# A change to a kernel

A Trainium2 kernel in raw Bass. Each change is traced through the code before it is run; then its result is given, and at the end why.

## The inputs

From the reference program:

~~~python
D_MODEL = 1024
BATCH = 1
SEQ = 256
DEPTH = 2
CTX_LEN = 256
GRID_W = 64
EPS = 1e-6
N_MOD = 6
HEAD_DIM = 64
ATTN_WIDTH = D_MODEL // 2
N_HEADS = ATTN_WIDTH // HEAD_DIM
N_KV_HEADS = 2
Q_PER_KV = N_HEADS // N_KV_HEADS
ROPE_THETA = 10000.0
ATTN_BLOCK = 128
SSD_WIDTH = D_MODEL - ATTN_WIDTH
SSD_HEAD_DIM = 64
SSD_HEADS = SSD_WIDTH // SSD_HEAD_DIM
SSD_GROUPS = 2
HEADS_PER_GROUP = SSD_HEADS // SSD_GROUPS
D_STATE = 128
CONV_WIDTH = 5
SSD_CHUNK = 128
D_FF = -(-8 * D_MODEL // (3 * 256)) * 256
Q_DIM = N_HEADS * HEAD_DIM
KV_DIM = N_KV_HEADS * HEAD_DIM
BC_DIM = SSD_GROUPS * D_STATE
XBC_DIM = SSD_WIDTH + 2 * BC_DIM
IN_DIM = Q_DIM + 2 * KV_DIM + SSD_WIDTH + XBC_DIM + SSD_HEADS
IN_SPLITS = (Q_DIM, Q_DIM + KV_DIM, Q_DIM + 2 * KV_DIM, Q_DIM + 2 * KV_DIM + SSD_WIDTH,
             Q_DIM + 2 * KV_DIM + SSD_WIDTH + XBC_DIM)
N_HEADS_2 = D_MODEL // HEAD_DIM
N_KV_HEADS_2 = 4
GROUP = N_HEADS_2 // N_KV_HEADS_2
RMS_EPS = 1e-6
NEG_INF = -1e30
def setup_inputs(seed=0):
    out = dict(first_inputs(seed))
    for name, value in second_inputs(seed + 1).items():
        if name != "x":
            out[name + "_2"] = value
    return out
def setup_inputs(seed=0):
    import zlib
    import numpy as np
    out = dict(_drawn_inputs(seed))
    spreads = {}
    factors = {'q_norm': 8.0,
     'k_norm': 8.0,
     'conv_b': 3.399,
     'd_skip': 2.742,
     'attn_gain_2': 3.714,
     'b_ada_2': 3.697,
     'kv_gain_2': 8.0,
     'b_kv_ada_2': 8.0,
     'cmp_pe_k_2': 5.642}
    for name, (base, spread) in spreads.items():
        noise = np.random.default_rng([zlib.crc32(name.encode()), seed]).standard_normal(out[name].shape)
        drawn = base * np.exp(spread * noise) if base else spread * noise
        out[name] = jnp.asarray(drawn.astype(out[name].dtype))
    for name, factor in factors.items():
        out[name] = (out[name] * factor).astype(out[name].dtype)
    return out
~~~

## The kernel

This version passes the check below. Parts that the changes do not touch are left out, as marked.

~~~python
import math
import numpy as np
import concourse.bass as bass
from concourse import mybir
F32 = mybir.dt.float32
I32 = mybir.dt.int32
U32 = mybir.dt.uint32
F32R = mybir.dt.float32r
ALU = mybir.AluOpType
ACT = mybir.ActivationFunctionType
AX = mybir.AxisListType.X
P = 128
D = 1024
KD = D // P
# ... lines 15 to 19 left out
HD = 64
LAT, CTX = 0, 1
# ... lines 22 to 25 left out
NCMP, CMPL, CMPS = 15, 32, 16
FCOL = 256
# ... lines 28 to 32 left out
class Engine:
    def __init__(self, nc, engine, name):
        self.e, self.sem, self.n, self.met = engine, nc.alloc_semaphore(name), 0, {}
    def now(self):
        return (self.sem, self.n)
    def wait(self, *marks):
        for sem, value in marks:
            if value > self.met.get(sem.name, 0):
                self.e.wait_ge(sem, value)
                self.met[sem.name] = value
# ... lines 43 to 45 left out
    def put(self, f, *a, after=(), **k):
        self.wait(*after)
        return self.free(f, *a, **k)
# ... lines 49 to 54 left out
        self.ap, self.sem, self.n, self.reader = ap, nc.alloc_semaphore(name), 0, None
# ... lines 56 to 81 left out
def build(nc, i, out):
    sp = Engine(nc, nc.sync, "s_sp")
    pe = Engine(nc, nc.tensor, "s_pe")
    ve = Engine(nc, nc.vector, "s_ve")
    ac = Engine(nc, nc.scalar, "s_ac")
# ... lines 87 to 96 left out
    def one_pass(ap):
        return bass.AP(tensor=views[ap.tensor.name], offset=ap.offset, ap=ap.ap)
# ... lines 99 to 120 left out
    psum = nc.alloc_psum_tensor("psum", [P, 8, 512], F32)
# ... lines 122 to 137 left out
    par, late = [0], [0]
# ... lines 139 to 149 left out
            const[name] = sb("c_" + name, list(arrays[name].reshape(P, -1).shape))
# ... lines 151 to 202 left out
    def meet():
        marks = [e.now() for e in (pe, ve, ac)]
        for e in (pe, ve, ac):
            e.wait(*marks)
    def bank_for_pe(b):
        pe.wait(*bank_free[b])
        return psum[:, b, :]
    def read_by(b, *marks):
        bank_free[b] = list(marks)
    def keep_busy(b, n):
        bk = bank_for_pe(b)
        for _ in range(n):
            t.matmul(bk[:, 0:256], ident[:], bc(ident[:], 1, 2), start=True, stop=True)
# ... lines 216 to 243 left out
            row_of[name] = nc.dram_tensor("rows_" + name, (m, 6 * D), F32).ap()
    stored, known_cols = {}, {}
    mod_tiles = [(job, j) for job in jobs[:2] for j in range(job[3])]
    slot_at, ahead, allow_ahead, last_half = {}, [0], [True], [None]
    FIRST, MB = 8, 7
# ... lines 249 to 291 left out
    def modulations():
        load_bias(0)
        fresh = True
        for q, ((name, w, b, nt, first, m, gs), j) in enumerate(mod_tiles):
# ... lines 296 to 298 left out
            for k in range(KD):
# ... lines 300 to 306 left out
                for g in range(4):
                    mm = t.matmul(psum[32 * g:32 * g + 32, MB, :], cs[:, k, :], slot.ap[:, g * 512:(g + 1) * 512],
                                  start=fresh, stop=ends, tile_position=(0, 32 * g))
                mm.then_inc(pe.sem, 1)
# ... lines 311 to 368 left out
        bk = bank_for_pe(6)
# ... lines 370 to 401 left out
    def load_columns(job, *parts):
        for which, tile, at_ in parts:
# ... lines 404 to 406 left out
            ve.wait(known_cols[job, tile])
            ac.wait(known_cols[job, tile])
# ... lines 409 to 434 left out
        ac.op(a.activation, dst, m_, ACT.Sqrt, after=[ve.now()])
        ve.op(v.reciprocal, dst, dst, after=[ac.now()])
# ... lines 437 to 441 left out
    def products3(out_, hi, lo, w_hi, w_lo, start, stop):
        hi, lo, w_hi, w_lo = (one_pass(z) for z in (hi, lo, w_hi, w_lo))
        t.matmul(out_, hi, w_hi, start=start, stop=False)
        t.matmul(out_, hi, w_lo, start=False, stop=False)
        return t.matmul(out_, lo, w_hi, start=False, stop=stop)
    def high(hi, src):
        return v.tensor_copy(one_pass(hi), src)
    def low(lo, src, hi):
# ... lines 450 to 491 left out
    def meet4():
        marks = [e.now() for e in (pe, ve, ac, po)]
        for e in (pe, ve, ac, po):
            e.wait(*marks)
    def x_tile(t4):
        return x[:, CTX if t4 < 2 else LAT, t4 % 2, :]
    TB = 4
    xhi = at("xhi", 0, 4096)[:].rearrange("p (k q) -> p k q", k=KD)
    xlo = at("xlo", 4096, 4096)[:].rearrange("p (k q) -> p k q", k=KD)
# ... lines 501 to 533 left out
        ac.op(a.activation, dst, m_, ACT.Sqrt, after=[ve.now()])
        ve.op(v.reciprocal, dst, dst, after=[ac.now()])
# ... lines 536 to 580 left out
        which, c = {0: (0, 1), 1: (0, 0), 3: (1, 1), 4: (1, 0)}.get(b, (None, None))
# ... lines 582 to 606 left out
        ve.op(v.reciprocal, dst, dst, after=[rooted])
# ... lines 608 to 610 left out
    def squares(tt, halves, scrap, done, which=(0, 1)):
        parts, marks = st[:, 18 + 8 * tt:20 + 8 * tt], []
# ... lines 613 to 615 left out
    def onward(s, tt, rows_, done, squared, gain, temp, sets, banks, ready, freed=(), t0=0, busy=0):
# ... lines 617 to 642 left out
        for half in range(2):
# ... lines 644 to 650 left out
        late, turned = [], {}
        def lower(keep):
            while len(late) > keep:
                lo_, hi_, r_, w_, last = late.pop(0)
                mark = ve.put(low, lo_, lo_, hi_, after=[r_])
                if last:
                    ready[w_, t0 + tt] = mark
        for which, hi, lo in sets:
            c_ = cols_for[which]
            lower(0)
            for half in range(2):
                b, engine = banks[half], (ve, ac)[half]
                if which == sets[0][0]:
                    bk = bank_for_pe(b)
                    if half == 0:
                        keep_busy(b, busy)
# ... lines 667 to 669 left out
                bk, ks = psum[:, b, :], slice(4 * half, 4 * half + 4)
                for k in range(4):
                    kk_ = 4 * half + k
                    scale, shift = c_[:, s, 0, kk_:kk_ + 1], c_[:, s, 1, kk_:kk_ + 1]
                    if half:
                        ac.put(a.activation, lo[:, kk_], bk[:, k * P:(k + 1) * P], ACT.Identity, scale=scale, bias=shift,
# ... lines 676 to 681 left out
                if hi is None:
                    ready.setdefault((which, t0 + tt), []).append(engine.now())
                else:
                    rounded = ac.put(a.activation, one_pass(hi[:, ks]), lo[:, ks], ACT.Copy, after=[engine.now()])
                    late.append((lo[:, ks], hi[:, ks], rounded, which, half == 1))
                    lower(1)
                yield ("half", "late")[half]
        lower(0)
    def modulated(s, tt, temp, normed, which, hi, lo, banks, ready, t0, busy):
        c_, bks, halves, turned = cols_for[which], [], [slice(4 * half, 4 * half + 4) for half in range(2)], {}
        for half, b in enumerate(banks):
            bks.append(bank_for_pe(b))
            if half == 0:
                keep_busy(b, busy)
# ... lines 696 to 698 left out
        for k in range(4, KD):
            of_act = ac.put(a.activation, lo[:, k], bks[1][:, (k - 4) * P:(k - 3) * P], ACT.Identity, scale=c_[:, s, 0, k:k + 1],
                            bias=c_[:, s, 1, k:k + 1], after=[turned[1]])
        read_by(banks[1], of_act)
        second = ac.put(a.activation, one_pass(hi[:, halves[1]]), lo[:, halves[1]], ACT.Copy, after=[of_act])
        yield "half"
        for k in range(4):
            of_dve = ve.put(v.tensor_scalar, lo[:, k], bks[0][:, k * P:(k + 1) * P], c_[:, s, 0, k:k + 1], c_[:, s, 1, k:k + 1],
                            ALU.mult, ALU.add, after=[turned[0]])
        read_by(banks[0], of_dve)
        first = ac.put(a.activation, one_pass(hi[:, halves[0]]), lo[:, halves[0]], ACT.Copy, after=[of_dve])
        ve.put(low, lo[:, halves[1]], lo[:, halves[1]], hi[:, halves[1]], after=[second])
        yield "late"
        ready[which, t0 + tt] = ve.put(low, lo[:, halves[0]], lo[:, halves[0]], hi[:, halves[0]], after=[first])
    def finish_off(chain):
        for _ in chain:
            pass
# ... lines 716 to 723 left out
    class Line:
# ... lines 725 to 734 left out
        def fetch_w(self, n):
# ... lines 736 to 738 left out
            late = w_late[w_slots.index(slot)]
            if slot.reader:
                sp.wait(slot.reader)
            tile, marks = slot.ap[:].rearrange("p (k c n) -> p k c n", k=KD, c=2), []
            for half, s_ in enumerate((slot, late)):
                ks = slice(4 * half, 4 * half + 4)
                for c in range(2):
                    nc.sync.dma_start(tile[:, ks, c, :], self.gv[c][:, ks, i_ * FCOL:(i_ + 1) * FCOL]).then_inc(s_.sem, 16)
                    s_.n += 16
                marks.append((s_.sem, s_.n))
            self.w_there[n] = marks
# ... lines 750 to 760 left out
        def high_w(self, n, half):
            if n < self.n:
                hi, raw = self.part(n, half)
                self.high[n, half] = ac.put(a.activation, one_pass(hi), raw, ACT.Copy,
                                            after=[self.w_there[n][half]] + ([self.hi_free] if self.hi_free else []) +
                                            ([self.up_[n - 2, 1]] if n >= 2 else []))
        def low_w(self, n, half):
            if n < self.n:
                hi, raw = self.part(n, half)
                self.w_low[n, half] = ve.put(low, raw, raw, hi, after=[self.high[n, half]])
        def d_hi(self, n):
            return ld_hi[1 if n == self.n - 1 else 0]
        def high_d(self, n):
            free = [s.reader for s in dot_slots] if n == self.n - 1 else [self.down_[n - 1] if n else self.up_[0, 1]]
            self.high[n] = ac.put(a.activation, one_pass(self.d_hi(n)[:]), d_slots[n % 2].ap[:], ACT.Copy,
                                  after=[self.d_there[n]] + free)
        def low_d(self, n):
            raw = d_slots[n % 2].ap[:]
            self.d_low[n] = ve.put(low, raw, raw, self.d_hi(n)[:], after=[self.high[n]])
        def up(self, n, tt):
            xh, xl, ready = self.streams[n // self.per]
            bk, q = bank_for_pe(4 + tt), slice(tt * P, (tt + 1) * P)
            if n == 0:
                keep_busy(4 + tt, self.busy[tt])
            hi, raw = self.hi_of(n), self.slots[n % 2].ap
            pe.wait(ready(tt))
            for k in range(KD):
                pe.wait(self.w_low[n, k // 4])
                cols = slice(k * 512, (k + 1) * 512)
                mm = products3(bk, xh[:, k, q], xl[:, k, q], hi[:, cols], raw[:, cols], k == 0, k == KD - 1)
            mm.then_inc(pe.sem, 1)
# ... lines 792 to 802 left out
        def turn(self, n, tt):
            bk = bank_for_pe(6)
# ... lines 805 to 807 left out
        def split_h(self, n, tt):
            src = psum[:, 6, 0:256].rearrange("p (k q) -> p k q", k=2)
            hi, lo = (z[:, n % 2, :, tt * P:(tt + 1) * P] for z in (lhT, lhl))
            rounded = ve.put(high, hi, src, after=[self.turn_[n, tt]] + ([self.down_[n - 2]] if n >= 2 else []))
            self.h_split[n, tt] = ve.put(low, lo, src, hi, after=[rounded])
            read_by(6, self.h_split[n, tt])
        def downs(self, n, tts, groups=range(4)):
            first, last = n % self.per == 0, n % self.per == self.per - 1
            pe.wait(self.d_low[n])
            for tt in tts:
                pe.wait(self.h_split[n, tt])
                q = slice(tt * P, (tt + 1) * P)
                for k, h in [(g // 2, g % 2) for g in groups]:
# ... lines 821 to 824 left out
                    mm = products3(bk, lhT[:, n % 2, k, q], lhl[:, n % 2, k, q], self.d_hi(n)[:, cols], d_slots[n % 2].ap[:, cols],
                                   first and k == 0, last and k == 1)
                mm.then_inc(pe.sem, 1)
# ... lines 828 to 832 left out
        def run(self, streams, side, fetch_next, split_next, last_chain, waiting=None, root_first=False):
# ... lines 834 to 837 left out
            def beside(n):
                if side and n >= not_yet[0]:
                    r = next(side, "over")
                    not_yet[0] = r if isinstance(r, int) else 0
                    beside_busy[0] = r != "over" and not not_yet[0]
            def condition(n, long):
# ... lines 844 to 847 left out
                elif n < end - 1 and (long or not beside_busy[0]):
# ... lines 849 to 854 left out
            for n in range(self.n):
                self.up(n, 0)
                if n == 0 and waiting:
                    finish_off(waiting)
# ... lines 859 to 902 left out
            if side:
                finish_off(side)
# ... lines 905 to 926 left out
            self.split_h(end, 1)
            self.downs(end - 1, (1,), range(3, 4))
            to(chains[0], "late" if root_first else "turn")
            self.downs(end, (1,))
            fetch_next(2)
            return chains[0], last_chain(1, self.summed[p_, 1])
    def norm_ahead(ask):
        ss = st[:, 0:4]
        for t4 in range(TB):
# ... lines 936 to 941 stand in the diff
                po.wait(pe.now())
                lates.append(ask_late_params())
            q, xb = slice(t4 * P, (t4 + 1) * P), xnb[:, t4 % 2]
            scaled = ac.op(a.activation, xb, x_tile(t4), ACT.Copy, scale=ss[:, t4:t4 + 1],
                           after=[known] + ([turned[t4 - 2]] if t4 >= 2 else []))
            for half in range(2):
                b = 2 * (t4 % 2) + half
                bk = bank_for_pe(b)
# ... lines 950 to 977 stand in the diff
        w = i["w_in"][l].rearrange("(p k) n -> p k n", k=KD)
        first = 0 if l == 0 else 2
        X0_, X1_, Q_, KV, Z_ = range(5)
        spans = [(XBC0, 512), (XBC0 + 512, 512), (Q0, 512), (K0, 256), (Z0, 512)]
        order = [X0_, X1_, Q_, KV, Z_] if l == 0 else [KV, X0_, X1_, Q_, Z_]
        x_there = {}
        tile_of, landed, split_of, slot_of_tile = {}, {}, {}, {}
        def fetch_tile(j):
# ... lines 986 to 988 left out
            late = w_late[w_slots.index(slot)]
# ... lines 990 to 992 left out
            for half, s in enumerate((slot, late)):
                ks = slice(4 * half, 4 * half + 4)
                nc.sync.dma_start(tile[:, ks, 0:n], w[:, ks, c:c + n]).then_inc(s.sem, 16)
                s.n += 16
                if j == KV:
                    nc.sync.dma_start(tile[:, ks, 256:264], w[:, ks, DT0:IN1]).then_inc(s.sem, 16)
                    s.n += 16
            tile_of[j], slot_of_tile[j], landed[j] = tile, slot, [(slot.sem, slot.n), (late.sem, late.n)]
        def hi_of_tile(j):
            width = 264 if j == KV else spans[j][1]
            return whi[order.index(j) % 2][:, 0:KD * width].rearrange("p (k n) -> p k n", k=KD)
        def split_tile(j):
            split_of[j] = []
            hi, tile = hi_of_tile(j), tile_of[j]
            for half in range(2):
# ... lines 1008 to 1018 stand in the diff
            acc = cacc[:, blk % 2, s0:2]
            ve.put(v.tensor_scalar, acc, xbcT[:, blk, s0:2, 0:T], convp[:, l, blk, 0:1], None, ALU.mult,
                   after=[evac[blk], ve.now()] + ([silu_of[blk - 2]] if blk >= 2 else []))
            for j in range(1, 5):
                ve.op(v.scalar_tensor_tensor, acc, xbcT[:, blk, s0:2, j:j + T], convp[:, l, blk, j:j + 1], acc,
                      ALU.mult, ALU.add)
            silu_of[blk] = ac.put(a.activation, xbcT[:, blk, s0:2, 2:258], acc, ACT.Silu, bias=convp[:, l, blk, 5:6],
                                  after=[ve.now()])
        def turn_x(t4):
            s, c0, b_ = t4 // 2, 2 + (t4 % 2) * P, 4 + t4 % 3
            bk = bank_for_pe(b_)
# ... lines 1030 to 1032 left out
            read_by(b_, ac.put(a.activation, xtok[:, t4, :], bk, ACT.Copy, after=[turned]))
        def turn_b(s):
            b_ = 5 + s
            bk = bank_for_pe(b_)
# ... lines 1037 to 1040 left out
            read_by(b_, ac.put(a.activation, btok[:, 2 * s:2 * s + 2, :], bk.rearrange("p (t n) -> p t n", t=2), ACT.Copy,
                              after=[turned]))
        k_buffers = (krot, kdup) if l == 0 else (krot1, kdup1)
        nq = 8 * (TB - first)
        q4 = qd[:, first:TB, :].rearrange("p t (h f) -> p t h f", f=HD)
# ... lines 1046 to 1050 left out
        def root_q():
            ac.wait(*[qs[p_] for p_ in range(first, TB)], ve.now())
            squared = ac.op(a.activation, sq.rearrange("p (t n) -> p t n", n=512), qd[:, first:TB, :], ACT.Square)
            qs["reduced"] = ve.op(v.tensor_reduce, qss, sq.rearrange("p (h f) -> p h f", f=HD), AX, ALU.add, after=[squared])
            rstd_in(qss, qtmp, HD)
        def weigh_q():
            ve.op(v.tensor_tensor, q4, q4, bc(qss.rearrange("p (t h) -> p t h", h=8), 3, HD), ALU.mult)
            ve.op(v.tensor_tensor, q4, q4, bc(bc(qkn[:, l, 0, :], 1, 8), 1, TB - first), ALU.mult)
# ... lines 1059 to 1064 left out
        def norm_k():
            k4 = kvd[:, :, 0:128].rearrange("p t (g f) -> p t g f", f=HD)
            krot, kdup = k_buffers
            sk = krot.rearrange("p (t g f) -> p t g f", t=TB, g=2)
            kss, ktmp = few[:, 64:72], few[:, 72:80]
            ve.op(v.tensor_tensor, sk, k4, k4, ALU.mult, after=[ks_[p_] for p_ in range(TB)] + [pe.now(), silu_of[6], silu_of[7]])
# ... lines 1071 to 1073 left out
            ve.op(v.tensor_tensor, k4, k4, bc(bc(qkn[:, l, 1, :], 1, 2), 1, TB), ALU.mult)
# ... lines 1075 to 1077 left out
        def turn_k():
            for g in range(2):
                bk = bank_for_pe(4 + g)
                pe.wait(ks_["dup"])
                for t4 in range(TB):
                    turned = pe.free(t.transpose, bk[:, t4 * P:(t4 + 1) * P], k_buffers[1][:, t4, g].rearrange("p a f -> p (a f)"),
                                     ident[:])
                read_by(4 + g, ac.put(a.activation, kT[:, g, :], bk, ACT.Copy, after=[turned]))
        def step_sizes():
            xx, e_, u_, ln, m_, dt, dtA, sp_ = (dts[:, n] for n in range(8))
            for d in range(2):
                ve.op(v.tensor_tensor, xx[:, d], kvd[:, :, 256:264], bc(dtp[:, l, 0, d, :], 1, TB), ALU.add,
                      after=[ks_[p_] for p_ in range(TB)])
# ... lines 1091 to 1104 left out
            for d in range(2):
                ve.op(v.tensor_tensor, dtA[:, d], dt[:, d], bc(dtp[:, l, 1, d, :], 1, TB), ALU.mult)
        def sink(j, p_, b, n, done):
            src = psum[:, b, 0:n]
            if j < 2:
                s0 = 1 if l == 1 and j == X1_ and p_ >= 2 else 0
                blk = 4 * j + p_
                evac[blk] = ac.put(a.activation, xbcT[:, blk, s0:2, 2:258],
                                   psum[:, b, s0 * T:512].rearrange("p (s q) -> p s q", q=T), ACT.Copy, after=[done])
                read_by(b, evac[blk])
            elif j == Q_:
                qs[p_] = ve.put(v.tensor_copy, qd[:, p_, :], src, after=[done])
                read_by(b, qs[p_])
            elif j == KV:
                ks_[p_] = ve.put(v.tensor_copy, kvd[:, p_, :], src, after=[done])
                read_by(b, ks_[p_])
            else:
                read_by(b, ac.put(a.activation, zs[:, p_, :], src, ACT.Silu, after=[done, qs["reduced"]]))
        def between(j, p_):
            if l == 0:
                first_layer(j, p_)
            else:
                second_layer(j, p_)
        def first_layer(j, p_):
# ... lines 1129 to 1138 stand in the diff
                    split_tile(Q_)
                conv(4 + p_)
            elif j == Q_:
                if p_ == 0:
                    rotations()
                if p_ == 2:
                    split_tile(KV)
                    turn_x(0)
                    turn_x(1)
# ... lines 1148 to 1150 left out
            elif j == KV:
# ... lines 1152 to 1155 left out
                if p_ == 1:
                    split_tile(Z_)
# ... lines 1158 to 1170 left out
        def second_layer(j, p_):
# ... lines 1172 to 1174 left out
            elif j == X0_:
                if p_ == 1:
                    split_tile(X1_)
                conv(p_)
            elif j == X1_:
# ... lines 1180 to 1186 left out
                conv(4 + p_)
            elif j == Q_:
                if p_ == 2:
                    split_tile(Z_)
# ... lines 1191 to 1197 left out
                if p_ == 2:
                    turn_k()
                    turn_rope(qd[:, 2:4, :].rearrange("p t (h f) -> p t h f", f=HD), qrot, 8)
        if l == 1:
            yield fetch_tile, split_tile, x_there
        for c0 in (0, 258):
            ve.put(v.memset, xbcT[:, :, :, c0:c0 + 2], 0.0, after=[pe.now()])
        if l == 0:
# ... lines 1206 to 1217 stand in the diff
            n = spans[j][1]
            width = 264 if j == KV else n
            hi, tile = hi_of_tile(j), tile_of[j]
            b = nb % 4
            if l == 1 and j == KV:
                b = (4, 5, 6, 4)[p_]
            else:
# ... lines 1225 to 1238 stand in the diff
                    c0 = T if l == 1 and j == 1 and p_ >= 2 else 0
                    mm = products3(bk[:, c0:512], hi[:, k, q], tile[:, k, q], xhi[:, k, c0:512], xlo[:, k, c0:512],
                                   k == 0, k == KD - 1)
                else:
                    mm = products3(bk[:, 0:width], xhi[:, k, q], xlo[:, k, q], hi[:, k, :], tile[:, k, :],
                                   k == 0, k == KD - 1)
            mm.then_inc(pe.sem, 1)
            pe.n += 1
            sink(j, p_, b, width, pe.now())
        for n, j in enumerate(order):
            start = first if j in (Q_, Z_) else 0
            for p_ in range(start, TB):
# ... lines 1251 to 1257 stand in the diff
                        fetch_tile(order[n + 2])
                if p_ != start:
                    fill(2)
                between(j, p_)
    smx = few[:, 0:8].rearrange("p (a m) -> p a m", a=2)
    smsum = few[:, 8:24].rearrange("p (a h) -> p a h", a=2)
    def turn_q(first):
        for t4 in range(first, TB):
            b = t4 % 4
            bk = bank_for_pe(b)
# ... lines 1268 to 1271 left out
            else:
                read_by(b, ac.put(a.activation, qT[:, t4], bk.rearrange("p (j q) -> p j q", j=4), ACT.Copy, after=[turned]))
        pe.wait(ve.now(), ac.now())
    def attend(first, cat4, scan_over):
# ... lines 1276 to 1278 left out
        exp_of, turned, copied, pv_of, outs, ready = {}, {}, {}, {}, {}, {}
        def scores(u):
# ... lines 1281 to 1283 left out
            for jj in range(nj):
                for par_ in range(2):
                    rows_ = slice(HD * par_, HD * par_ + HD)
                    qk = pe.free(t.matmul, psum[:, par_, jj * nk:(jj + 1) * nk], qT[rows_, t4, h0 // 2 + jj, :],
                                 kT[rows_, g, 0:nk], start=True, stop=True)
# ... lines 1289 to 1292 left out
        def exponents(u):
# ... lines 1294 to 1297 left out
            for m_ in range(2 * nj):
                par_, jj = divmod(m_, nj)
                h = h0 + 2 * jj + par_
                exp_of[u] = ac.put(a.activation, Pj[:, buf, m_ * nk:(m_ + 1) * nk], bk[:, m_, :], ACT.Exp,
                                   bias=mx[:, m_:m_ + 1], scale=0.125, accum_out=smsum[:, t4 % 2, h:h + 1])
            for b in range(2):
                read_by(b, exp_of[u])
        def turn(u, half):
            buf = u % 2
            b2 = (MB if mod_over else 4 if scan_over else 2) if half else 2
            bk = bank_for_pe(b2)
# ... lines 1309 to 1313 left out
            if half == 0:
                copied[u, half] = ac.put(a.activation, dst, bk, ACT.Copy, after=free)
# ... lines 1316 to 1318 left out
        def values(u, half):
            t4, h0, nk = units[u]
            nj, g, buf, nb = 512 // nk, h0 // 4, u % 2, nk // P
# ... lines 1322 to 1324 left out
            for jj in range(nj):
                h, m_ = h0 + 2 * jj + half, half * nj + jj
                for kb in range(nb):
                    c0 = (m_ * nb + kb) * P
                    mm = t.matmul(psum[:, 3, h * HD:(h + 1) * HD], PTj[:, buf, c0:c0 + P],
                                  kvd[:, kb, 128 + g * HD:128 + (g + 1) * HD], start=(kb == 0), stop=(kb == nb - 1))
            if half == 0:
                return
            mm.then_inc(pe.sem, 1)
# ... lines 1334 to 1356 left out
    def scan(l, first, cat4):
# ... lines 1358 to 1361 left out
        bk = bank_for_pe(6)
# ... lines 1363 to 1368 left out
        ac.put(a.activation, dte, dte, ACT.Exp, after=[ve.now()])
# ... lines 1370 to 1372 left out
        for n in range(first // 2, 2):
            bk = bank_for_pe(4 + n)
# ... lines 1375 to 1379 left out
            kept = ac.put(a.activation, smat[:, 2 * n:2 * n + 2], bk.rearrange("p (t g q) -> p t g q", t=2, g=2), ACT.Copy,
# ... lines 1381 to 1389 left out
        for n, (d, t4) in enumerate(chain):
# ... lines 1391 to 1394 left out
            bk = bank_for_pe(b)
# ... lines 1396 to 1410 left out
        for t4 in range(first, TB):
# ... lines 1412 to 1423 left out
            for d in range(2):
# ... lines 1425 to 1428 left out
                pair = psum[:, 4:6, :].rearrange("p b (h q) -> p (b h) q", q=P)
                ve.put(v.tensor_tensor, dec[:, d], pair, bc(acum[:, d, t4, :], 2, P), ALU.subtract,
# ... lines 1431 to 1459 left out
            o = bank_for_pe(6)
            pe.wait(masked, fed)
            for h in range(8):
                for d in range(2):
                    mm = t.matmul(o[:, h * HD:(h + 1) * HD], dec[:, d, h, :], xdt[:, d, h * HD:(h + 1) * HD],
                                  start=(d == 0), stop=(d == 1))
            mm.then_inc(pe.sem, 1)
# ... lines 1467 to 1477 left out
        ve.op(v.reciprocal, root, root, after=[rooted])
# ... lines 1479 to 1482 left out
        for t4 in range(first, TB):
# ... lines 1484 to 1488 left out
    def joint_mix(l):
        first = 0 if l == 0 else 2
        if l == 1:
            keep_busy(4, 8)
        meet4()
        keep = w_slots[(ring["w"] + 1) % 2]
        cat4 = keep.ap[:].rearrange("p (t n) -> p t n", t=TB)
# ... lines 1496 to 1500 left out
        while halves:
            for g in list(halves):
                if n % 3 == 2 and g is not halves[0]:
                    continue
                if next(g, "end") == "end":
                    halves.remove(g)
                    scan_over.append(g)
# ... lines 1508 to 1510 left out
    def joint_out_fetch(l, j):
        w = i["w_out"][l].rearrange("(p k) n -> p k n", k=KD)
        slot = w_slot()
        late = w_late[w_slots.index(slot)]
# ... lines 1515 to 1517 left out
        for half, s in enumerate((slot, late)):
            ks = slice(4 * half, 4 * half + 4)
            nc.sync.dma_start(tile[:, ks, :], w[:, ks, j * 512:(j + 1) * 512]).then_inc(s.sem, 16)
            s.n += 16
        return slot, tile, [(slot.sem, slot.n), (late.sem, late.n)]
    def joint_out(l, cat4, keep, fetched, line, ready):
# ... lines 1524 to 1526 left out
        parts, landed = {0: [], 1: []}, {0: [], 1: []}
        def fetch_part(half):
# ... lines 1529 to 1534 left out
            parts[1].append(part)
            landed[1].append((s.sem, s.n))
# ... lines 1537 to 1541 left out
        parts[0], landed[0] = [tile0[:, 0:4], tile0[:, 4:8]], landed0
        w_low, cat_split, done = {}, {}, {}
        def high_part(j, half):
            ks = slice(4 * half, 4 * half + 4)
            return ac.put(a.activation, one_pass(his[j][:, ks]), parts[j][half], ACT.Copy, after=[landed[j][half]])
        def low_part(j, half, rounded):
            ks = slice(4 * half, 4 * half + 4)
            w_low[j, half] = ve.put(low, parts[j][half], parts[j][half], his[j][:, ks], after=[rounded])
        def split(j, half):
            low_part(j, half, high_part(j, half))
        def turn_cat(t4):
            for half in range(2):
# ... lines 1554 to 1559 left out
                rounded = ac.put(a.activation, one_pass(xhi[part]), src, ACT.Copy, after=[turned])
                cat_split[t4] = ve.put(low, xlo[part], src, xhi[part], after=[rounded])
                read_by(b, cat_split[t4])
        def piece(j, t4, between=None):
# ... lines 1564 to 1568 left out
            for k in range(KD):
# ... lines 1570 to 1572 left out
                mm = products3(bk, xhi[:, k, q], xlo[:, k, q], his[j][:, k, :], parts[j][k // 4][:, k % 4, :], k == 0, k == KD - 1)
            mm.then_inc(pe.sem, 1)
# ... lines 1575 to 1586 left out
        def from_banks(s, tt, gain, sets, ready_, t0=0, early=(), busy=0):
            t4 = 2 + tt if l else tt
            marks = (done[0, t4], done[1, t4])
# ... lines 1590 to 1593 left out
        rounded = [high_part(0, half) for half in range(2)]
# ... lines 1595 to 1699 left out
    class Weights:
        def __init__(self, tiles, his, order, now=True, place=None, follows=None):
# ... lines 1702 to 1708 left out
        def fetch(self, j):
            w, c, n = self.tiles[j]
            halves, landed = thirds[self.place[j]], []
# ... lines 1712 to 1722 left out
            for part, src_, (ap, s) in zip(parts, srcs, halves):
                nc.sync.dma_start(part, src_).then_inc(s.sem, 16)
                s.n += 16
                landed.append((s.sem, s.n))
            self.at_[j] = (parts, landed, [s for ap, s in halves])
        def split(self, j, free=(), halves=(0, 1)):
            parts, landed, slots = self.at_[j]
# ... lines 1730 to 1735 left out
            hi, u, marks = self.split_[j]
            if u is not None:
                free = [self.hi_read[u]] if self.hi_read[u] else []
            for half in halves:
                rounded = ac.put(a.activation, one_pass(hi[half]), parts[half], ACT.Copy, after=[landed[half]] + list(free))
                marks.append(ve.put(low, parts[half], parts[half], hi[half], after=[rounded]))
        def piece(self, j, out_, xh, xl, q, x_split, between=None):
            (parts, landed, slots), (hi, u, marks) = self.at_[j], self.split_[j]
            for k in range(KD):
                if k == KD // 2 and between:
                    between()
                pe.wait(marks[k // 4], x_split)
                mm = products3(out_, xh[:, k, q], xl[:, k, q], hi[k // 4][:, k % 4, :], parts[k // 4][:, k % 4, :], k == 0,
                               k == KD - 1)
            mm.then_inc(pe.sem, 1)
# ... lines 1751 to 1768 left out
    def rope_both(d, o, heads, after, tiles=slice(0, NT)):
# ... lines 1770 to 1775 left out
        bk = bank_for_pe(b)
# ... lines 1777 to 1785 left out
    def attend2(units, qTp, kTd, vals, mask, finish, aside, wanted, tail, busy=None):
        exp_of, turned, copied, pv_of, outs, group, ready = {}, {}, {}, {}, {}, {}, {}
        def scores(u):
# ... lines 1789 to 1792 left out
            for jj in range(nj):
                for par_ in range(2):
                    rows_, h = slice(HD * par_, HD * par_ + HD), h0 + 2 * jj + par_
# ... lines 1796 to 1799 left out
            k0, bias = mask(tt)
# ... lines 1801 to 1831 left out
        def values(u):
            br, tt, h0, nk = units[u]
            nj, buf, nb = 512 // nk, u % 2, nk // P
# ... lines 1835 to 1839 left out
            for n in range(2 * nj):
                par_, jj = divmod(n, nj)
                h = h0 + 2 * jj + par_
                for kb in range(nb):
                    c0 = (n * nb + kb) * P
                    mm = t.matmul(psum[:, 6, (h % 8) * HD:(h % 8 + 1) * HD], PkT[:, buf, c0:c0 + P], vals(br, kb, h // 4),
                                  start=(kb == 0), stop=(kb == nb - 1))
            mm.then_inc(pe.sem, 1)
# ... lines 1848 to 1872 left out
    class OutProduct:
        def __init__(self, finished):
            self.finished, self.x_split = finished, {}
        def turn_cat(self, tt, banks):
            for half in range(2):
# ... lines 1878 to 1883 left out
                rounded = ac.put(a.activation, one_pass(xh_a[part]), src, ACT.Copy, after=[turned])
# ... lines 1885 to 1915 left out
    def sparse_attention(a_in, there, chains, orders, line, ready):
# ... lines 1917 to 1926 left out
        a_in.split(KV, halves=(0,))
        to(c1, "turn")
        a_in.split(KV, halves=(1,))
# ... lines 1930 to 1938 left out
        def index_scores(tt):
# ... lines 1940 to 1942 left out
            for r0 in range(0, 8, 2 * nj):
# ... lines 1944 to 1946 left out
                for jj in range(nj):
                    for par_ in range(2):
                        rows_, h = slice(HD * par_, HD * par_ + HD), r0 + 2 * jj + par_
# ... lines 1950 to 2098 left out
    def native_attention(b_in, there, chains, orders):
# ... lines 2100 to 2146 left out
        def hidden_of(n):
            bk = bank_for_pe(6)
            pe.wait(got["blocks", n])
            parts, landed, slots = b_in.at_[(W1K, W1V)[n]]
            for c in range(16):
                if c % 8 == 0:
                    pe.wait(landed[c // 8])
# ... lines 2154 to 2177 left out
        def compressed_values():
# ... lines 2179 to 2187 left out
            for q in range(4):
                rows_ = slice(32 * q, 32 * q + NCMP)
# ... lines 2190 to 2207 left out
        def block_scores():
            ve.op(v.memset, pcf, 0.0)
            pe.wait(got["qT", 0], got["qT", 1], got["kc"], *bank_free[4], *bank_free[5])
            for tt in range(NT):
                for h in range(16):
                    rows_ = slice(HD * (h % 2), HD * (h % 2) + HD)
# ... lines 2214 to 2464 left out
    GATE, UP, DOWN = range(3)
# ... lines 2466 to 2517 left out
        bk = bank_for_pe(6 + tt)
# ... lines 2519 to 2523 left out
        for half in range(2):
# ... lines 2525 to 2531 left out
        for half in range(2):
# ... lines 2533 to 2558 left out
        bk, bt = bank_for_pe(6), bank_for_pe(7)
# ... lines 2560 to 2584 left out
        ve.put(v.memset, moe_y, 0.0, after=[pe.now()])
# ... lines 2586 to 2624 left out
    def moe_first():
        v_low, v_h, v_tr, v_ev, v_one, v_gated, v_scat, v_sum, v_xl, v_yl = (
            nc.alloc_semaphore("s_qv" + n) for n in ("low", "h", "tr", "ev", "one", "gated", "scat", "sum", "xl", "yl"))
# ... lines 2628 to 2638 left out
        def high_part(c, g, half):
# ... lines 2640 to 2644 left out
            a.activation(one_pass(hi_of(c, g, half)), raw(c, g, half), ACT.Copy).then_inc(a_high, 1)
        def low_part(c, g, half):
            v.wait_ge(a_high, 2 * place_of[c, g] + half + 1)
            low(raw(c, g, half), raw(c, g, half), hi_of(c, g, half)).then_inc(v_low, 1)
        def up(g, c):
# ... lines 2650 to 2653 left out
            for k in range(KD):
# ... lines 2655 to 2661 left out
                if k % 4 == 3:
                    mm.then_inc(q_use, 1)
# ... lines 2664 to 2674 left out
        def turn(g):
# ... lines 2676 to 2680 left out
            mm.then_inc(p_tr, 1)
        def split_h(g):
# ... lines 2683 to 2688 left out
            low(hl4, src, hT4).then_inc(v_ev, 1)
        def downs(g):
# ... lines 2691 to 2698 left out
            for group in order:
# ... lines 2700 to 2704 left out
                mm.then_inc(q_use, 1)
# ... lines 2706 to 2715 left out
        def gather_rows(p, r):
# ... lines 2717 to 2731 left out
            mm.then_inc(p_xsum, 1)
# ... lines 2733 to 2759 left out
        def turn_gates(e):
# ... lines 2761 to 2766 left out
            mm.then_inc(p_gt, 1)
# ... lines 2768 to 2775 left out
        def rows_out(e):
# ... lines 2777 to 2779 left out
            for h in range(2):
                a.wait_ge(q_use, used(DOWN, per * (e + 1) - 1) - (1 - h if e == NEXP - 1 else 0))
                a.activation(one_pass(yhi[:, h * 512:(h + 1) * 512]), psum[:, h, :], ACT.Copy, scale=gslot).then_inc(a_yexp, 1)
# ... lines 2783 to 2791 left out
        def scatter(e, h):
# ... lines 2793 to 2800 left out
            for tt in range(NT):
                t.matmul(psum[:, back(e, h, tt), :], one_pass(scat[:, tt, :]), one_pass(ylo[h]), start=False, stop=True).then_inc(
# ... lines 2803 to 2945 left out
    def moe(c):
# ... lines 2947 to 2953 left out
        def run(e):
# ... lines 2955 to 2960 left out
            def load(i_, u):
                nc.sync.wait_ge(fs["gu"], at("gu", i_, -1))
                tile = ws[u].ap[:].rearrange("p (k c n) -> p k c n", k=KD, c=2)
                for half, sem in ((0, ws[u].sem), (1, wl_[u].sem)):
                    ks = slice(4 * half, 4 * half + 4)
                    for g in range(2):
                        src = gv[g][:, bass.ds(e, 1), ks, bass.ds(i_ * FCOL, FCOL)].rearrange("p e k n -> p (e k) n")
                        nc.sync.dma_start(tile[:, ks, g, :], src).then_inc(sem, 16)
            def split_w(i_, u):
                v.wait_ge(wl_[u].sem, landed(wn2, 32, u, i_))
# ... lines 2971 to 2974 left out
                low(lo, lo, w_hi[u]).then_inc(fs["wl"], 1)
            def split_d(i_, u):
                v.wait_ge(ds[u].sem, landed(dn_, 16, u, i_))
# ... lines 2978 to 2980 left out
                low(ds[u].ap[:], ds[u].ap[:], d_hi[u]).then_inc(fs["dl"], 1)
# ... lines 2982 to 2985 left out
            def up(i_, u):
# ... lines 2987 to 2990 left out
                t.wait_ge(ws[u].sem, landed(wn, 32, u, i_))
                for k in range(KD):
                    if k == 4 and whole:
                        t.wait_ge(wl_[u].sem, landed(wn2, 32, u, i_))
# ... lines 2995 to 3005 left out
                mm.then_inc(fs["gu"], 1)
# ... lines 3007 to 3013 left out
            def turn(i_, u):
# ... lines 3015 to 3018 left out
                mm.then_inc(fs["tr"], 1)
# ... lines 3020 to 3024 left out
                low(hl1[:, u], src, hT1[:, u]).then_inc(fs["ev"], 1)
            def downs(i_, u, start=False, stop=False):
# ... lines 3027 to 3035 left out
                mm.then_inc(fs["dn"], 1)
            def step(i_, u, ahead_=True):
# ... lines 3038 to 3045 left out
                elif isinstance(i_, int):
# ... lines 3047 to 3049 left out
                    low(xe_lo, XTe[:, 4:8], xe_hi).then_inc(fs["xl"], 1)
# ... lines 3051 to 3078 left out
            mm.then_inc(fs["scat_t"], 1)
# ... lines 3080 to 3085 left out
            for h in range(2):
                a.activation(yexp[:, h * 512:(h + 1) * 512], psum[:, h, :], ACT.Copy).then_inc(fs["yexp"], 1)
# ... lines 3088 to 3099 left out
        def gather(e, of):
# ... lines 3101 to 3106 left out
            for half in range(2):
# ... lines 3108 to 3112 left out
                mm.then_inc(fs["xsum"], 1)
                a.wait_ge(fs["xsum"], of("xsum", 2, 3 + half))
                a.activation(XTe[:, 4 * half:4 * half + 4, :], psum[:, 6 + half, :].rearrange("p (k q) -> p k q", k=4),
                             ACT.Copy).then_inc(fs["xte"], 1)
# ... lines 3117 to 3188 left out
~~~

## The check

Each version is built for the chip and then run in the instruction-level simulator with its race detector on. The run must end, and the outputs must be finite and agree with the reference within bounds. A version can fail by a data race, a semaphore race, a deadlock, NaN or inf, wrong values, a read of memory that it has not written, or a refusal by the build. The simulator fills memory that was never written with NaN and refuses most reads of bytes that still belong to an earlier tile.

## Change 1, to the kernel above

~~~diff
--- before.py
+++ after.py
@@ -936,6 +936,7 @@
             ac.op(a.activation, xnb[:, t4 % 2], x_tile(t4), ACT.Square, accum_out=ss[:, t4:t4 + 1], after=[(s_x, 32)])
         known, turned = rstd_in(ss, st[:, 4:8], D), {}
         pe.wait(params)
+        late_copies = []
         for t4 in range(TB):
             mod_step()
             if t4 == ask:
@@ -950,28 +951,27 @@
                 pe.wait(scaled)
                 for k in range(4):
                     turned[t4] = pe.free(t.transpose, bk[:, k * P:(k + 1) * P], xb[:, 4 * half + k:D:KD], ident[:])
-                read_by(b, ve.put(v.tensor_copy, xlo[:, 4 * half:4 * half + 4, q], bk.rearrange("p (k q) -> p k q", k=4),
-                                  after=[turned[t4]]))
-    def modulate_ahead(between_):
-        marks, late, raw = [], None, ve.now()
-        split = between_(0)
-        next(split)
+                columns_, rows_ = xlo[:, 4 * half:4 * half + 4, q], bk.rearrange("p (k q) -> p k q", k=4)
+                if t4 == TB - 1:
+                    late_copies.append((columns_, rows_, turned[t4], b))
+                else:
+                    read_by(b, ve.put(v.tensor_copy, columns_, rows_, after=[turned[t4]]))
+        return late_copies
+    def modulate_ahead(rests, raw):
+        marks, late = [], None
         for k in range(KD):
             q, c_ = slice(0, T), cols_for[0]
             ve.put(v.tensor_scalar, xlo[:, k, q], xlo[:, k, q], c_[:, CTX, 0, k:k + 1], c_[:, CTX, 1, k:k + 1],
                    ALU.mult, ALU.add, after=[ve.now()])
             q = slice(T, 2 * T)
             ac.put(a.activation, xlo[:, k, q], xlo[:, k, q], ACT.Identity, scale=c_[:, LAT, 0, k:k + 1],
-                   bias=c_[:, LAT, 1, k:k + 1], after=[known_cols["mod0", 0], raw])
+                   bias=c_[:, LAT, 1, k:k + 1], after=[known_cols["mod0", 0], *raw])
             rounded = ac.op(a.activation, one_pass(xhi[:, k]), xlo[:, k], ACT.Copy, after=[ve.now()])
+            if k in rests:
+                rests[k]()
             if late:
                 marks.append(ve.put(low, xlo[:, k - 1], xlo[:, k - 1], xhi[:, k - 1], after=[late]))
             late = rounded
-            if k == 3:
-                split = between_(1)
-                next(split)
-            if k in (1, 5):
-                finish_off(split)
         marks.append(ve.put(low, xlo[:, KD - 1], xlo[:, KD - 1], xhi[:, KD - 1], after=[late]))
         return marks
     def joint_in(l):
@@ -1008,11 +1008,29 @@
                 ks = slice(4 * half, 4 * half + 4)
                 rounded = ac.put(a.activation, one_pass(hi[:, ks]), tile[:, ks], ACT.Copy, after=[landed[j][half]])
                 split_of[j].append(ve.put(low, tile[:, ks], tile[:, ks], hi[:, ks], after=[rounded]))
-        def split_first(half):
-            hi, tile, ks = hi_of_tile(0), tile_of[0], slice(4 * half, 4 * half + 4)
-            rounded = ac.put(a.activation, one_pass(hi[:, ks]), tile[:, ks], ACT.Copy, after=[landed[0][half]])
-            yield
-            split_of.setdefault(0, []).append(ve.put(low, tile[:, ks], tile[:, ks], hi[:, ks], after=[rounded]))
+        first_high, first_low = {}, []
+        def first_rounded(half):
+            ks = slice(4 * half, 4 * half + 4)
+            first_high[half] = ac.put(a.activation, one_pass(hi_of_tile(0)[:, ks]), tile_of[0][:, ks], ACT.Copy,
+                                      after=[landed[0][half]])
+        def first_rest(pair):
+            ks = slice(2 * pair, 2 * pair + 2)
+            tile = tile_of[0][:, ks]
+            first_low.append(ve.put(low, tile, tile, hi_of_tile(0)[:, ks], after=[first_high[pair // 2]]))
+        def first_products():
+            for p_ in range(2):
+                bk = bank_for_pe(p_)
+                keep_busy(p_, 9 if p_ == 0 else 0)
+            hi, tile = hi_of_tile(0), tile_of[0]
+            for k in range(KD):
+                pe.wait(first_low[k // 2], x_split[k])
+                for p_ in range(2):
+                    q = slice(p_ * P, (p_ + 1) * P)
+                    mm = products3(psum[:, p_, :], hi[:, k, q], tile[:, k, q], xhi[:, k, :], xlo[:, k, :], k == 0, k == KD - 1)
+                    if k == KD - 1:
+                        mm.then_inc(pe.sem, 1)
+                        pe.n += 1
+                        sink(0, p_, p_, 512, pe.now())
         evac, silu_of, qs, ks_ = {}, {}, {}, {}
         def conv(blk):
             s0 = 1 if l == 1 and blk >= 6 else 0
@@ -1129,10 +1147,11 @@
             if j == X0_:
                 if p_ == 0:
                     split_tile(X1_)
-                if p_ == 1:
+                if p_ == 2:
                     prepare(lates[0])
                     conv(0)
-                if p_ > 0:
+                    conv(1)
+                if p_ > 1:
                     conv(p_)
             elif j == X1_:
                 if p_ == 1:
@@ -1206,12 +1225,19 @@
             allow_ahead[0] = False
             for _ in range(3):
                 mod_step()
-            norm_ahead(2)
+            late_copies = norm_ahead(2)
             fetch_tile(X0_)
             fetch_tile(X1_)
+            first_rounded(0)
+            for columns_, rows_, turned_, b in late_copies:
+                read_by(b, ac.put(a.activation, columns_, rows_, ACT.Copy, after=[turned_]))
+            raw = (ve.now(), ac.now())
+            first_rounded(1)
+            first_rest(0)
             load_columns("mod0", (0, 0, 0))
+            ve.wait(*raw)
             allow_ahead[0] = True
-            x_split = modulate_ahead(split_first)
+            x_split = modulate_ahead({0: lambda: first_rest(1), 2: lambda: first_rest(2), 4: lambda: first_rest(3)}, raw)
         nb = 0
         def product(j, p_):
             nonlocal nb
@@ -1225,14 +1251,12 @@
                 nb += 1
             bk = bank_for_pe(b)
             q = slice(p_ * P, (p_ + 1) * P)
-            keep_busy(b, {(0, X0_, 0): 9, (1, Z_, 2): 6}.get((l, j, p_), 0))
+            keep_busy(b, {(1, Z_, 2): 6}.get((l, j, p_), 0))
             if l == 1:
                 for t4 in (range(TB) if j < 2 else (p_,)):
                     pe.wait(x_there[0, t4])
             for k in range(KD):
-                if (l, j, p_, k) == (0, X0_, 0, 4):
-                    keep_busy((b + 1) % 4, 6)
-                pe.wait(split_of[j][k // 4])
+                pe.wait(first_low[k // 2] if (l, j) == (0, X0_) else split_of[j][k // 4])
                 if l == 0:
                     pe.wait(x_split[k])
                 if j < 2:
@@ -1251,7 +1275,11 @@
                 if l == 1 and j == KV and p_ == 2:
                     yield
                     split_tile(X0_)
-                product(j, p_)
+                if (l, j, p_) == (0, X0_, 0):
+                    first_products()
+                    nb = 2
+                elif (l, j, p_) != (0, X0_, 1):
+                    product(j, p_)
                 if p_ == TB - 1:
                     slot_of_tile[j].reader = pe.now()
                     if n + 2 < len(order):
~~~

### Trace

1. Hunks in order.
   - `norm_ahead`: for `t4 == 3` the two bank-to-`xlo` copies (banks 2, 3) are collected in `late_copies` and returned, not issued on VectorE.
   - `modulate_ahead(rests, raw)`: `raw` becomes a tuple from the caller, and closures run at chosen `k`.
   - `split_first` is replaced by `first_rounded`, `first_rest` and `first_products`. They touch `whi[0]`, `tile_of[0]`, banks 0 and 1, and the list `first_low`.
   - `first_layer`: `prepare`, `conv(0)` and `conv(1)` move from `p_ == 1` to `p_ == 2`.
   - Setup for `l == 0`: new issue order, with the late copies on ScalarE.
   - `product`: two `keep_busy` uses go, and the X0 wait reads `first_low[k // 2]`.
   - Main loop: trips (0, X0_, 0) and (0, X0_, 1) are replaced, and `nb = 2`.

2. Late copies, bank life. At `t4 = 3`, `b = 2 * (t4 % 2) + half` gives banks 2 and 3. Each tuple stores its own destination, source, `turned[t4]` at that half, and `b`. Until `read_by(b, ac.put(...))` runs, `bank_free[2]` and `bank_free[3]` hold an older mark. Can PE take those banks in that gap? The printed code in between is two `fetch_tile` calls and `first_rounded(0)`, none of which issues a matmul. Afterwards `read_by` holds the ScalarE mark. The next PE use is X0 trip `p_ = 2`: `nb = 2`, `b = nb % 4 = 2`, and `bank_for_pe(2)` waits for that mark. Trip 3 does the same with bank 3. Closed.

3. Late copies, operands. ScalarE may read PSUM and write SBUF. The shapes are [128, 4, 128] on both sides, as before. The destination is `xlo` columns 384 to 511, and the wait is on `turned_`. The `ident` transposes of `xnb` are PE instructions, and the mark of a half's fourth transpose covers the earlier ones, since matmuls complete in program order.

4. Do the consumers of `xlo` now wait on the right engine? Columns 0 to 255 (`t4` 0, 1) and 256 to 383 (`t4` 2) come from VectorE, 384 to 511 from ScalarE. `raw = (ve.now(), ac.now())` is taken after the late copies, so it carries both marks. At `k = 0`, VectorE scales 0:256 in place after `ve.now()`. ScalarE scales 256:512 in place after `*raw`, which covers the `t4 = 2` copy and its own two late copies; an explicit wait on its own mark is there, so no reliance on queue order is needed. `rounded` then waits on `ve.now()`, which includes this `k`'s tensor_scalar. Its dependence on the preceding ScalarE write goes through `ac.op`, as in the old text; the body of `op` is left out. `low` for `k - 1` waits on `late`. Trips 4 and 7 repeat the pattern, and the last `low` is after the loop, so `marks` has 8 entries in `k` order. The values match the old ones.

5. `raw` used to be taken inside `modulate_ahead`, after `load_columns`; now it is taken before. Does ScalarE lose an ordering on `c_`? If `load_columns` wrote the columns with VectorE, the old `ve.now()` covered that and the new one does not. The printed lines end with `ve.wait(known_cols[job, tile])` and `ac.wait(known_cols[job, tile])`. Both engines thus wait on the same producer mark. The Identity also names `known_cols["mod0", 0]`. `modulated` reads `c_` on ScalarE with only `after=[turned[1]]`, so it too leans on that `ac.wait`. Lines 404 to 406 and what follows 408 are left out; on the printed lines the column read stays ordered.

6. Splitting the first weight tile. `first_rounded(0)` follows `fetch_tile(X0_)`, so `landed[0]` and `tile_of[0]` exist. It writes `whi[0][:, 0:4]` and `first_rounded(1)` writes 4:8. `first_rest(0)` runs next, then pairs 1, 2, 3 at `k` = 0, 2, 4. Pair to high: 0//2 = 0, 1//2 = 0, 2//2 = 1, 3//2 = 1, matching rows 0:2, 2:4, 4:6, 6:8. `first_low` gets four marks in order, so `k // 2` indexes 0 to 3 correctly. VectorE's in-place subtraction waits on the ScalarE mark, which itself waited on the DMA count; the order is transitive.

7. Can the earlier `first_rounded(0)` overwrite something still read, such as `xnb`, through shared addresses? The layout of `whi` is left out. The old first rounding waited on `landed` and, through `load_columns`, on the mod0 columns; it named no wait for `turned[3]`. What drops is the preceding `ac.wait(known_cols...)`. No printed line shows `whi[0]` sharing bytes with a buffer that wait protected.

8. `first_products`. `bank_for_pe(0)` and `bank_for_pe(1)` wait on the VectorE copies of `t4 = 2`, which had banks 0 and 1. `keep_busy(0, 9)` writes bank 0 only; the later `k == 0` product starts afresh over all 512 columns. For `k = 0`, `pe.wait(first_low[0], x_split[0])`, then both `p_`: `hi[:, 0, 0:128]` into bank 0, `hi[:, 0, 128:256]` into bank 1. Are two open groups a conflict? The Trainium skill's PSUM page says a start clears the bits of the whole bank holding its output, and only that bank; the groups sit in separate banks, so neither clears the other. At `k = 7`, `stop` is set, `mm.then_inc` and `pe.n += 1` run once for each `p_`, then `sink` runs with the matching mark. For `p_ = 0` PE continues into bank 1 while ScalarE reads bank 0, a different bank. The operand choice equals `product`'s for `j < 2` with `c0 = 0`.

9. Names. `first_products` reads `x_split`, `sink` and `evac`, all bound before the call. `nb = 2` is set in `joint_in`, where `product` holds it nonlocal. Does anything visible still read `split_of[0]` for `l == 0`? The only printed wait chooses `first_low` there, for trips 2 and 3. For `l == 1`, `split_tile(X0_)` fills `split_of[0]`, and that branch is kept.

10. Loop trips. `p_ = 0`: both blocks done, then `split_tile(X1_)` into `whi[1]`. `p_ = 1`: no product, `fill(2)`, no convolution. `p_ = 2`: product, `prepare`, `conv(0)`, `conv(1)`, then `conv(2)`, which needs `silu_of[0]` and `evac[2]`, both present. `p_ = 3`: `conv(3)` needs `silu_of[1]`. Every block is convolved once, and `prepare` still precedes all of them. The reader mark of the slot is set at `p_ = 3`, after all X0 reads.

11. Deadlock. Each added wait names an increment issued earlier in program order: the ScalarE rounding waits on DMAs already queued, whose slot waits name earlier PE work; the late copies wait on earlier transposes; VectorE's `ve.wait(*raw)` on ScalarE work already issued. No cycle follows.

12. Weighing. No certain fault was met. The riskiest new access is ScalarE's Identity on `xlo[:, k, 256:512]`, whose inputs now come from two engines; `after=[known_cols["mod0", 0], *raw]` closes it. What remains is the hidden body of `load_columns` and the addresses of `whi`. The version is expected to pass.

Verdict before the run: it passes the check (chance of passing: 86 in 100).

### Result

The version passed the check. It also gave the right result on a Trainium2 chip.

## Why change 1 passed

A near version failed with a data race:

~~~text
RaceCondition: Single-core race (core 0)
READ(xlo_102) without proper synchronization with prior op WRITE(xlo_102) which is Activation instruction #15, but this READ is only synchronized with Activation instructions through #14.
Prior Instruction I-456 : ACT Activation wait:S[s_pe]>=36 out=[dt.float32@xlo_102_set+384:[[4096, 128], [512, 4], [1, 128]]] in=[dt.float32@psum_set+1024:[[4096, 128], [1, 512]], 0, 1, 0] func=ActivationFunctionType.Copy  update:S[s_ac]++1
[cut]
~~~

From that version to this one:

~~~diff
--- before.py
+++ after.py
@@ -966,5 +966,5 @@
             q = slice(T, 2 * T)
             ac.put(a.activation, xlo[:, k, q], xlo[:, k, q], ACT.Identity, scale=c_[:, LAT, 0, k:k + 1],
-                   bias=c_[:, LAT, 1, k:k + 1], after=[known_cols["mod0", 0], raw])
+                   bias=c_[:, LAT, 1, k:k + 1], after=[known_cols["mod0", 0], *raw])
             rounded = ac.op(a.activation, one_pass(xhi[:, k]), xlo[:, k], ACT.Copy, after=[ve.now()])
             if k in rests:
@@ -1238,5 +1238,5 @@
             ve.wait(*raw)
             allow_ahead[0] = True
-            x_split = modulate_ahead({0: lambda: first_rest(1), 2: lambda: first_rest(2), 4: lambda: first_rest(3)}, raw[0])
+            x_split = modulate_ahead({0: lambda: first_rest(1), 2: lambda: first_rest(2), 4: lambda: first_rest(3)}, raw)
         nb = 0
         def product(j, p_):
~~~

The weakest place is the `xlo` columns of the last token tile. Columns 384 to 511 used to be copied out of banks 2 and 3 by VectorE. Now ScalarE does it with `ac.put(a.activation, columns_, rows_, ACT.Copy, after=[turned_])`. In `modulate_ahead`, ScalarE then rewrites columns 256 to 511 in place, so its input comes from two engines. `raw = (ve.now(), ac.now())` is taken after both late copies, and `*raw` puts both marks on that Identity.

The near version passed `raw[0]`, the VectorE mark alone. Its message names the write: an Activation Copy to `xlo` at offset 384 from PSUM offset 1024, which is bank 2 at 512 words a bank. That is the first late copy, Activation #15. The reader was synchronized only through #14. The message does not name the reader; it is likely the Identity at `k = 0`, because VectorE still ran `ve.wait(*raw)` and its scaling touches only columns 0 to 255.

The rule follows from the message and the one wait that the diff changes: a ScalarE read of what an earlier ScalarE instruction wrote needs a wait that covers that write (such as its own mark or a later ScalarE mark) or an explicit drain; queue order alone does not count.

The rest holds: `first_low` has four marks indexed by `k // 2`, and the two interleaved products lie in separate banks.

The trace in hindsight. Step 4 decided it: it placed the 384 to 511 write on ScalarE and found the explicit own-engine mark in `*raw`, so that nothing leans on queue order. Step 12 named that same access. Steps 5 and 7 rested on left-out lines, the body of `load_columns` and the addresses of `whi`. Step 11 guessed at the slot waits inside `fetch_tile`, which are not printed. The pass settles those three doubts for the checker, and the chip gave the right result as well.

To carry over. When a copy moves from one engine to another, list every later reader of those bytes, including readers on the new engine itself, and check that each has a wait that covers the new writer's write, not only the old one's.
